# A change to a kernel

A Trainium2 kernel in raw Bass. Each change is traced through the code before it is run; then its result is given, and at the end why.

## The inputs

From the reference program:

~~~python
D_MODEL = 1024
BATCH = 1
SEQ = 256
DEPTH = 1
GRID_W = 64
CTX_LEN = 256
MIX_W = D_MODEL
GDN_W = MIX_W // 2
GDN_DK = 128
GDN_DV = 128
GDN_HEADS = GDN_W // GDN_DV
SSM_W = MIX_W - GDN_W
SSM_HEADDIM = 64
SSM_HEADS = SSM_W // SSM_HEADDIM
SSM_GROUPS = 2
SSM_STATE = 128
SHORT_CONV = 3
CHUNK = 64
D_FF = ((8 * D_MODEL // 3 + 127) // 128) * 128
FFN_CONV = 3
EPS = 1e-6
GDN_SPLITS = (GDN_HEADS * GDN_DK, GDN_HEADS * GDN_DK, GDN_HEADS * GDN_DV, GDN_W, 2 * GDN_HEADS, 2 * GDN_HEADS)
SSM_SPLITS = (SSM_W, SSM_W, SSM_GROUPS * SSM_STATE, SSM_GROUPS * SSM_STATE, 2 * SSM_HEADS)
IN_DIM = sum(GDN_SPLITS) + sum(SSM_SPLITS)
GDN_CONV_CH = 2 * GDN_HEADS * GDN_DK + GDN_HEADS * GDN_DV
SSM_CONV_CH = SSM_W + 2 * SSM_GROUPS * SSM_STATE
HEAD_DIM = 64
MIX_WIDTH = D_MODEL
A_HEADS = MIX_WIDTH // (2 * HEAD_DIM)
A_KV_HEADS = max(1, A_HEADS // 4)
B_HEADS = MIX_WIDTH // HEAD_DIM - A_HEADS
A_WIDTH = A_HEADS * HEAD_DIM
A_KV_WIDTH = A_KV_HEADS * HEAD_DIM
TOP_K = 2
def setup_inputs(seed=0):
    out = dict(first_inputs(seed))
    for name, value in second_inputs(seed + 1).items():
        if name != "x":
            out[name + "_2"] = value
    return out
def setup_inputs(seed=0):
    import zlib
    import numpy as np
    out = dict(_drawn_inputs(seed))
    spreads = {}
    factors = {'ffn_conv_b': 3.762,
     'q_norm_g_2': 3.066,
     'k_norm_g_2': 4.416,
     'out_norm_a_g_2': 11.465,
     'out_norm_b_g_2': 11.508,
     'router_group_b_2': 12.219,
     'router_expert_b_2': 22.27,
     'final_norm_g_2': 7.333,
     'norm2_g_2': 4.668}
    for name, (base, spread) in spreads.items():
        noise = np.random.default_rng([zlib.crc32(name.encode()), seed]).standard_normal(out[name].shape)
        drawn = base * np.exp(spread * noise) if base else spread * noise
        out[name] = jnp.asarray(drawn.astype(out[name].dtype))
    for name, factor in factors.items():
        out[name] = (out[name] * factor).astype(out[name].dtype)
    return out
~~~

## The kernel

This version passes the check below. Parts that the changes do not touch are left out, as marked.

~~~python
import math
from contextlib import ExitStack
import concourse.bass as bass
from concourse import mybir
P = 128
D = 1024
L = 256
T = L // P
KD = D // P
EPS = 1e-6
GH, SH, SG, SP_ = 4, 8, 2, 64
FF = 2816
KF = FF // P
ARENA = 28560
NE, DE, SLOT = 32, 512, 64
NPAIR = NE // 2
EXTRA = 8
NU = NE + EXTRA
HD = 64
SCALE = HD ** -0.5
LEVELS = 7
GRID = 64
WQ, WK, WV, WZG = 0, 512, 1024, 1536
WZS, WXS, WBC = 2064, 2576, 3088
ROWS = {}
# ... lines 26 to 30 left out
NROWS = 3 * P
assert _at <= NROWS
RV = {}
# ... lines 34 to 37 left out
NRV = _at
CO = {}
# ... lines 40 to 44 left out
NCO = _at
def build(nc, ap, out):
    f32, i32 = mybir.dt.float32, mybir.dt.int32
    ACT, ALU, AX = mybir.ActivationFunctionType, mybir.AluOpType, mybir.AxisListType.X
    MUL, ADD, SUB = ALU.mult, ALU.add, ALU.subtract
    stack = ExitStack()
    with stack:
        sems = {}
        def S(name):
            if name not in sems:
                sems[name] = stack.enter_context(nc.semaphore(name))
            return sems[name]
        ring = stack.enter_context(nc.sbuf_tensor("ring", [P, 6 * 4096], f32))
        A = stack.enter_context(nc.sbuf_tensor("arena", [P, ARENA], f32))
        units = stack.enter_context(nc.sbuf_tensor("units", [P, NU + 2], i32))
        ps = [stack.enter_context(nc.psum_tensor(f"bank{i}", [P, 512], f32)) for i in range(8)]
        top = [0]
        def take(n, at=None):
            a = top[0] if at is None else at
            if at is None:
                top[0] += n
            assert a + n <= ARENA, (a, n)
            return A[:, a:a + n]
        co = take(NCO)
        C = lambda k, n: co[:, CO[k]:CO[k] + n]
# ... lines 70 to 74 left out
        V = lambda k, i, n=1: col[:, ROWS[k] + i:ROWS[k] + i + n]
        rowv = take(NRV)
        R = lambda k, n: rowv[:, RV[k]:RV[k] + n]
# ... lines 78 to 85 left out
        def lay(at, n):
            assert F0 + at + n <= ARENA, (at, n)
            return A[:, F0 + at:F0 + at + n]
        def tiles(v, t):
            return v.rearrange("p (t n) -> p t n", t=t)
# ... lines 91 to 93 left out
        BN, Z = tiles(lay(10752, 1024), 4), tiles(lay(11776, 2048), 2)
        hT, ctx = tiles(lay(13824, 4096), KD), tiles(lay(17920, 2048), 2)
        St = lay(13824, 1024).rearrange("p (d h e) -> p d h e", d=2, h=4)
        ht = tiles(lay(14848, 1024), 2)
# ... lines 98 to 105 left out
        def scratch(at, n):
            return ring[:, 4 * 4096 + at:4 * 4096 + at + n]
# ... lines 108 to 114 left out
        csil = tiles(scratch(7696, 256), KD)
        wsm = tiles(lay(20960, 256), KD)
        arow = [lay(21216, 512), yoff]
        junk0 = scratch(4096, 1024)
# ... lines 119 to 149 left out
        SL, GT = tiles(lay(2824, 2 * (NU + 2)), 2), tiles(lay(2912, 2 * (NU + 2)), 2)
# ... lines 151 to 173 left out
        SQ_AT = (5, 7, 9, 11, 20, 21)
        def kq_block(n):
            return kT[:, n, :] if n < 4 else qT[:, 2 * n - 8:2 * n - 6, :].rearrange("p h t -> p (h t)")
        def tile_of(u, d):
            step = u % 2
            return (step if d == 0 else 1 - step) + (2 if u < 2 else 0)
        def pieces(u, l):
            if u < 2:
                return {1: [(0, "e")], 5: [(1, "e")]}.get(l, [])
            return {1: [(0, "a")], 2: [(0, "b")], 3: [(0, "e"), (0, "c")], 4: [(1, "a")], 5: [(1, "b")],
                    6: [(1, "e"), (1, "c")]}.get(l, [])
        def prepare(u, l):
            if u >= 4 or (u < 2 and l in (3, 6)):
                return []
            return [(u, 1 if l < 4 else 0, "gnk"[(l - 1) % 3])]
        STEPS = [(0, 1, "g"), (0, 0, "g"), (0, 1, "n"), (0, 0, "n")] + \
                [st for u in range(1, 4) for l in range(1, LEVELS) for st in prepare(u, l)]
        def step(u, d, kind):
            return STEPS.index((u, d, kind)) + 1
        def prep_bank(u, d, kind):
            return pA[d] if (u, kind) == (0, "n") else pD[d]
        def last_step(u, d):
            return step(u, d, "k" if u >= 2 else "n")
        def heads(v, n, e):
            return v.rearrange("p (h e) -> p h e", h=n, e=e)
        def wide(v, n):
            return v.unsqueeze(2).to_broadcast([P, v.shape[1], n])
        def each(v, h):
            return v.unsqueeze(1).to_broadcast([P, h, v.shape[1]])
        def rope(kind, t):
            at = CO["rope"] + (kind * T + t) * 2 * HD
            return co[:, at:at + HD], co[:, at + HD:at + 2 * HD]
        def slot(s):
            return ring[:, s * 4096:(s + 1) * 4096]
        chunks = []
        def cols(w, c0, n):
            return (lambda s: slot(s)[:, 0:KD * n].rearrange("p (k n) -> p k n", k=KD),
                    w[:, c0:c0 + n].rearrange("(k p) n -> p k n", p=P))
        def rows(w, k0, nk):
            return (lambda s: slot(s)[:, 0:nk * D].rearrange("p (k n) -> p k n", k=nk),
                    w[k0 * P:(k0 + nk) * P, :].rearrange("(k p) n -> p k n", p=P))
        def add(view, done, value):
            chunks.append((view, done, value))
            return len(chunks) - 1
        ada_ch = [add(cols(ap["w_ada"], 512 * i, 512), "rows_ps", i + 1) for i in range(4)]
        proj_ch = []
        PROJ = (WK, WV, WXS, WBC, WQ, WZG, WZS)
        PEND = (4, 8, 12, 16, 20, 22, 24)
# ... lines 222 to 227 left out
        for c in range(6):
            n = min(512, FF - 512 * c)
            ga_ch.append(add(cols(ap["w_gate"], 512 * c, n), "gate_ps", min(4 * c + 4, KF)))
            up_ch.append(add(cols(ap["w_up"], 512 * c, n), "up_ps", min(4 * c + 4, KF)))
        dn_ch = [add(rows(ap["w_down"], 4 * c, min(4, KF - 4 * c)), "down_ps", c + 1 if c < 5 else 9) for c in range(6)]
        IN2 = ((0, 512), (512, 256), (768, 512), (1280, 512), (1792, 512))
        in2_ch = [add(cols(ap["w_in2"], c0, n), "in2_ps", 2 * i + 2) for i, (c0, n) in enumerate(IN2)]
        wo2_ch = [add(cols(ap["w_out2"], 512 * c, 512), "wo2_ps", 2 * c + 2) for c in range(2)]
        NCH = len(chunks)
        base = [len(range(s, NCH, 4)) for s in range(4)] + [0, 0]
        def arrived(pe, n):
            pe.wait_ge(S(f"loaded{n % 4}"), 16 * (n // 4 + 1))
            return chunks[n][0][0](n % 4)
        block = stack.enter_context(nc.Block())
        @block.sync
        def _(sp):
# ... lines 244 to 247 left out
            ORDER = (("e_gate", 0), ("e_gate", 1), ("e_up", 0), ("e_up", 1), ("e_down", 0), ("e_down", 1))
            def expert(e, s):
                name = ORDER[s][0]
                nk = 4 if name == "e_down" else KD
                sp.dma_start(slot(s).rearrange("p (o k n) -> p o k n", o=1, k=nk),
                             ap[name][bass.ds(e, 1), :, :].rearrange("o (k p) n -> p o k n", p=P)) \
                    .then_inc(S(f"loaded{s}"), 16)
# ... lines 255 to 260 left out
            def load_pair(p, e):
                for s, (sem, n) in enumerate((("eg_ps", 1), ("eg_ps", 1), ("eu_ps", 1), ("eu_ps", 1),
                                              ("yn_ps", 2), ("yn_ps", 2))):
                    sp.wait_ge(S(sem), n * p)
                    expert(e[ORDER[s][1]], s)
# ... lines 266 to 276 left out
        def _(g):
            def mul(o_, a, b):
                return nc.gpsimd.tensor_tensor(o_, a, b, MUL)
            g.dma_start(co, ap["consts"]).then_inc(S("in_consts"), 16)
            g.dma_start(tiles(vecs, 3), ap["vec_rows"].rearrange("(i p) n -> p i n", p=P)).then_inc(S("in_vecs"), 16)
            g.dma_start(rowv, ap["rowv"].to_broadcast([P, NRV])).then_inc(S("in_rest"), 16)
            g.dma_start(wsm, ap["w_small"].rearrange("(k p) n -> p k n", p=P)).then_inc(S("in_rest"), 16)
            for n in range(6):
                g.wait_ge(S("item_silu"), n + 1 if n < 4 else 20)
# ... lines 286 to 297 left out
                    mul(Ws[:, :, :], Ws[:, :, :], each(mask[d], 8)).then_inc(S("ws_mask"), 1)
                    if n > 1:
                        g.wait_ge(S("yd_ps"), n - 1)
                    mul(heads(xdt, 8, SP_), heads(xsN[:, t, :], 8, SP_),
                        wide(dtv[:, t, 12 * d + 4:12 * d + 12], SP_)).then_inc(S("xdt_ready"), 1)
                if kind == "e":
                    n = 2 * u + d + 1
                    if n > 1:
                        g.wait_ge(S("hs_ps"), n - 1)
                    mul(heads(xde, 8, SP_), heads(xsN[:, t, :], 8, SP_),
                        wide(dtkd[:, t, 12 * d + 4:12 * d + 12], SP_)).then_inc(S("xde_ready"), 1)
            def strip(u, d, l):
                mul(Mn[d][l % 2], NTu[u % 2][d], each(lvl[d][l], 4)).then_inc(S(f"mn{d}"), 1)
            for d in range(2):
                g.wait_ge(S("prep"), step(0, d, "n"))
                strip(0, d, 0)
            for d in range(2):
                strip(0, d, 1)
            for u in range(4):
                for l in range(1, LEVELS):
                    if l + 1 < LEVELS:
                        for d in range(2):
                            g.wait_ge(S(f"p_ps{d}"), u * LEVELS + l)
                            if l == 1:
                                g.wait_ge(S(f"x{d}"), u * LEVELS + 1)
                            strip(u, d, l + 1)
                    for d, kind in pieces(u, l):
                        piece(u, d, kind)
                if u < 3:
                    for d in range(2):
                        g.wait_ge(S(f"p_ps{d}"), (u + 1) * LEVELS)
                        g.wait_ge(S("prep"), step(u + 1, d, "n"))
                        strip(u + 1, d, 0)
                    for d in range(2):
                        t = tile_of(u, d)
                        g.wait_ge(S(f"mn{d}"), LEVELS * (u + 1))
                        mul(NTu[u % 2][d], heads(kN[:, t, :], 4, P), wide(kd[:, t, 12 * d:12 * d + 4], P)) \
                            .then_inc(S(f"kd{d}"), 1)
                    for d in range(2):
                        strip(u + 1, d, 1)
                        if u >= 1:
                            g.wait_ge(S("prep"), step(u + 1, d, "k"))
                            mul(PTu[(u + 1) % 2][d], PTu[(u + 1) % 2][d], each(mask[d], 4)).then_inc(S(f"pt{d}"), 1)
            g.wait_ge(S("yd_rd"), 4)
            for t in range(T):
                mul(yacc[:, t, :], yacc[:, t, :], Z[:, t, 512:1024]).then_inc(S("y_gated"), 1)
            for i in range(16):
                mul(dg[i], ident, mod[:, (16 if i < 8 else 32) + i, 0:1].to_broadcast([P, P])).then_inc(S("dg"), 1)
            for t in range(T):
                g.wait_ge(S("in2_ev"), 8 + t + 1)
            link_n = 0
            for t in range(T):
                src = pj[:, t, 768:1792]
                s4, r4 = src.rearrange("p (h a e) -> p h a e", h=16, a=2), \
                    rotb[:, t, :].rearrange("p (h a e) -> p h a e", h=16, a=2)
                cos, sin = rope(1, t)
                for a in range(2):
                    mul(r4[:, :, a, :], s4[:, :, 1 - a, :], each(sin[:, 32 * a:32 * a + 32], 16)) \
                        .then_inc(S("pool_rot"), 1)
                link_n += 2
                g.wait_ge(S("pool_rot"), link_n)
                mul(heads(src, 16, HD), heads(src, 16, HD), each(cos, 16)).then_inc(S("pool_rot"), 1)
                link_n += 1
                g.wait_ge(S("pool_rot"), link_n)
                nc.gpsimd.tensor_tensor(src, src, rotb[:, t, :], ADD).then_inc(S("rot_b"), 1)
            g.wait_ge(S("pv_ps"), 16)
            g.wait_ge(S("s_exp"), 32)
            g.wait_ge(S("s_max"), 16)
            nc.gpsimd.memset(yN[:, 0:512], 0.0).then_inc(S("yn_a"), 1)
            nc.gpsimd.memset(yN[:, 512:1024], 0.0).then_inc(S("yn_v"), 1)
            nc.gpsimd.memset(gselT, 0.0).then_inc(S("gt_ev"), 1)
        @block.scalar
        def _(a):
            act = nc.scalar.activation
            a.dma_start(craw, ap["cc"]).then_inc(S("in_c"), 16)
            a.dma_start(x, ap["x"].rearrange("(t p) n -> p t n", p=P)).then_inc(S("in_x"), 16)
            a.dma_start(ctx, ap["ctx"].rearrange("(t p) n -> p t n", p=P)).then_inc(S("in_ctx"), 16)
            a.wait_ge(S("in_c"), 16)
            a.wait_ge(S("v_early"), 1)
            act(csil[:, :, 0:2], craw, ACT.Silu).then_inc(S("c_silu"), 1)
            def rows_copy(j):
                a.wait_ge(S("rows_ps"), j + 1)
                if j >= 2:
                    a.wait_ge(S("fold_ps"), j - 1)
                act(arow[j % 2], ps[2 * (j % 2)][:, :], ACT.Copy).then_inc(S("rows_ev"), 1)
            def rms(k, srcs, space, ready=None):
                for i, s in enumerate(srcs):
                    if k == 0 and i in (0, 2):
                        a.wait_ge(S("in_ctx" if i else "in_x"), 16)
                    if k or i:
                        a.wait_ge(S("rms_sq"), (2 + 2 * k if k else 0) + i)
                    if ready:
                        a.wait_ge(S("x_step"), ready[i])
                    act(space, s, ACT.Square, accum_out=stat[:, i:i + 1]).then_inc(S("rms_sq"), 1)
                a.wait_ge(S("rms_mean"), k + 1)
                act(rstd[:, 0:len(srcs)], stat[:, 0:len(srcs)], ACT.Sqrt).then_inc(S("rms_root"), 1)
            rms(0, [x[:, 0, :], x[:, 1, :], ctx[:, 0, :], ctx[:, 1, :]], junk0)
            for j in range(4):
                rows_copy(j)
            a.wait_ge(S("mod"), 1)
            for k in range(0, KD, 2):
                a.wait_ge(S("ht_ps"), k + 1)
                b = ps[4 + k % 4]
                act(hT[:, k, 0:L], b[:, 0:L], ACT.Identity, scale=scale1[:, k, 0:1], bias=mod[:, k, 0:1])
                act(hT[:, k, L:2 * L], b[:, L:2 * L], ACT.Identity, scale=scale1[:, k, 1:2],
                    bias=mod[:, k, 1:2]).then_inc(S("ht_ev"), 1)
            def silu_item(i):
                n, _, _, dest = item(i)
                a.wait_ge(S("conv_v"), i + 1)
                if 7 <= i < 12:
                    a.wait_ge(S("tr_ps"), i - 6)
                act(dest, cconv[i % 2][:, 0:n], ACT.Silu).then_inc(S("item_silu"), 1)
            def k_rows(i):
                a.wait_ge(S("tr_ps"), 10 + i + 1)
                act(kN[:, :, i * P:(i + 1) * P], tiles(ps[6 + i % 2][:, :], 4), ACT.Copy).then_inc(S("kn_ev"), 1)
            rows_copy(4)
            for i in range(24):
                b = ps[4 + i % 2]
                if i in (4, 8, 12, 16, 20, 22):
                    rows_copy(4 + (4, 8, 12, 16, 20, 22).index(i) + 1)
                if i < 20:
                    n, taps, wb, _ = item(i)
                    if i >= 2:
                        a.wait_ge(S("item_silu"), i - 1)
                    a.wait_ge(S("item_ps"), i + 1)
                    act(cconv[i % 2][:, 0:n], b[:, 0:n], ACT.Identity, scale=col[:, taps[1]:taps[1] + 1],
                        bias=0.0 if wb is None else col[:, wb:wb + 1]).then_inc(S("conv_a"), 1)
                    if i >= 1:
                        silu_item(i - 1)
                    if i == 19:
                        silu_item(19)
                else:
                    j = i - 20
                    a.wait_ge(S("item_ps"), i + 1)
                    act(Z[:, j % 2, 512 * (j // 2):512 * (j // 2) + 512], b[:, :], ACT.Silu).then_inc(S("z_ev"), 1)
                    k_rows(j)
                if i in SQ_AT:
                    n = SQ_AT.index(i)
                    a.wait_ge(S("sq_ps"), n + 1)
                    if n >= 2:
                        a.wait_ge(S("kq_norm"), n - 1)
                    act(root[n % 2], ps[3][:, :], ACT.Sqrt, scale=1.0 if n < 4 else float(P),
                        bias=C("eps", 4)[:, 0:1] if n < 4 else C("eps", 4)[:, 1:2]).then_inc(S("kq_root"), 1)
                if i == 21:
                    a.wait_ge(S("exp_arg"), 1)
                    act(gtmp[:, :, :], gtmp[:, :, :], ACT.Exp).then_inc(S("exp_done"), 1)
                    a.wait_ge(S("exp_done"), 1)
                    act(beta[:, :, :], beta[:, :, :], ACT.Exp)
                    act(nega, R("alog", 24), ACT.Exp)
                    act(gtmp[:, :, :], gtmp[:, :, :], ACT.Ln, bias=C("eps", 4)[:, 2:3]).then_inc(S("exp_done"), 1)
            rows_copy(11)
            rows_copy(12)
            a.wait_ge(S("exp_arg"), 2)
            act(egc[:, :, :], gc[:, :, :], ACT.Exp)
            act(etot[:, :, :], etot[:, :, :], ACT.Exp)
            act(kd[:, :, :], kd[:, :, :], ACT.Exp).then_inc(S("exp_done"), 1)
            def decays(u, d, kind):
                if kind == "g":
                    a.wait_ge(S("prep"), step(u, d, "g"))
                    act(E[d], E[d], ACT.Exp).then_inc(S(f"e_exp{d}"), 1)
            for st in STEPS[:2]:
                decays(*st)
            for u in range(4):
                for l in range(1, LEVELS):
                    for d in range(2):
                        a.wait_ge(S(f"p_ps{d}"), u * LEVELS + l + 1)
                        act(Pv[d], tiles(pA[d][:, :], 4), ACT.Copy).then_inc(S(f"p_ev{d}"), 1)
                        if l >= 2:
                            a.wait_ge(S(f"xt_ps{d}"), u * (LEVELS - 2) + l - 1)
                            act(XT[d], tiles(pC[d][:, :], 4), ACT.Copy).then_inc(S(f"xt_ev{d}"), 1)
                    for d, kind in pieces(u, l):
                        if kind == "c":
                            a.wait_ge(S("ws_arg"), 2 * (2 * (u - 2) + d + 1))
                            act(Ws[:, :, :], Ws[:, :, :], ACT.Exp).then_inc(S("ws_exp"), 1)
                    for st in prepare(u + 1, l):
                        decays(*st)
            for t in range(T):
                a.wait_ge(S("y_gated"), t + 1)
                act((xdt, xde)[t], yacc[:, t, :], ACT.Square, accum_out=stat[:, 8 + t:9 + t]).then_inc(S("y_sq"), 1)
            for n, (c0, c1) in enumerate(((8, 10), (0, 8))):
                a.wait_ge(S("mean"), n + 1)
                act(rstd[:, c0:c1], stat[:, c0:c1], ACT.Sqrt).then_inc(S("root"), 1)
            def columns(nth, dest, scale, bias=None):
                for k in range(KD):
                    a.wait_ge(S("cols_ps"), nth * KD + k + 1)
                    act(dest[:, k, :], ps[2 + k % 2][:, 0:L], ACT.Identity, scale=scale(k),
                        bias=0.0 if bias is None else bias(k)).then_inc(S("cols_ev"), 1)
            columns(0, mixT, lambda k: V("mixg", k))
            rms(1, [x[:, 0, :], x[:, 1, :]], junk, (3, 4))
            columns(1, hT2, lambda k: scale2[:, k:k + 1], lambda k: mod[:, 24 + k, 0:1])
            a.dma_start(fng1, ap["fng"].to_broadcast([P, D])).then_inc(S("in_rows"), 16)
            a.dma_start(fng2, ap["fng2"].to_broadcast([P, D])).then_inc(S("in_rows"), 16)
            a.dma_start(n2row, ap["n2row"].to_broadcast([P, D])).then_inc(S("in_rows"), 16)
            a.dma_start(bias, ap["bias"].rearrange("(t p) n -> p t n", p=P)).then_inc(S("in_rows"), 16)
            def ffn_silu(b):
                a.wait_ge(S("f_taps"), b + 1)
                if b >= 2:
                    a.wait_ge(S("f_hid"), b - 1)
                act(fs[b % 2], fa[b % 2], ACT.Silu).then_inc(S("f_silu"), 1)
            for b in range(KF):
                if b >= 2:
                    a.wait_ge(S("f_silu"), b - 1)
                a.wait_ge(S("gate_ps"), b + 1)
                act(fa[b % 2], ps[b % 2][:, 0:L], ACT.Identity, scale=V("fconv", 4 * KF + b),
                    bias=V("fconvb", b)).then_inc(S("f_mid"), 1)
                if b >= 1:
                    ffn_silu(b - 1)
            ffn_silu(KF - 1)
            rms(2, [x[:, 0, :], x[:, 1, :]], junk, (6, 8))
            rms(3, [x[:, 0, :], x[:, 1, :]], junk, (9, 10))
            columns(2, uT, lambda k: V("n1b", k))
            for i, (c0, n) in enumerate(IN2):
                for t in range(T):
                    j = 2 * i + t
                    a.wait_ge(S("in2_ps"), j + 1)
                    act(pj[:, t, c0:c0 + n], ps[4 + j % 4][:, 0:n], ACT.Copy).then_inc(S("in2_ev"), 1)
            a.wait_ge(S("mean"), 3)
            act(rstd[:, 0:20], stat[:, 0:20], ACT.Sqrt).then_inc(S("root"), 1)
            for i in range(13):
                a.wait_ge(S("qt_ps"), i + 1)
                act(qkT[0:HD, 2 * i:2 * i + 2, :], ps[i % 2][0:HD, :].rearrange("p (h t) -> p h t", h=2),
                    ACT.Copy).then_inc(S("qt_ev"), 1)
            def prob_rows(h):
                a.wait_ge(S("pt_ps"), h + 1)
                if h >= 2:
                    a.wait_ge(S("pv_ps"), h - 1)
                act(prT[h % 2], ps[2 + h % 2][:, :].rearrange("p (k t q) -> p k t q", k=2, t=2),
                    ACT.Copy).then_inc(S("pt_ev"), 1)
            for h in range(16):
                a.wait_ge(S("s_max"), h + 1)
                if h >= 2:
                    a.wait_ge(S("pt_ps"), h - 1)
                for t in range(T):
                    src = ps[h % 2][:, t * L:(t + 1) * L] if h < 8 else sc[h % 2][:, t, :]
# ... lines 532 to 543 left out
            rms(4, [x[:, 0, :], x[:, 1, :]], junk, (13, 14))
            columns(3, u2T, lambda k: V("n2b", k))
            a.wait_ge(S("exp_arg"), 3)
            act(ra[0][:, :, 0:4], ra[0][:, :, 0:4], ACT.Exp)
# ... lines 548 to 551 left out
            def pair(p):
                a.wait_ge(S("eg_ps"), p + 1)
                act(sg, ps[5][:, :], ACT.Silu).then_inc(S("sg"), 1)
                a.wait_ge(S("hidT_ps"), p + 1)
                act(hidT, tiles(ps[5][:, :], 4), ACT.Copy).then_inc(S("hidT_ev"), 1)
                a.wait_ge(S("gather_ps"), p + 2)
                act(xsel[:, 0:4, :], tiles(ps[6][:, :], 4), ACT.Copy).then_inc(S("xsel_a"), 1)
                a.wait_ge(S("yn_ps"), 2 * p + 1)
                act(yN[:, 0:512], ps[5][:, :], ACT.Copy).then_inc(S("yn_a"), 1)
# ... lines 561 to 567 left out
        def _(v):
            tt, ts, stt = nc.vector.tensor_tensor, nc.vector.tensor_scalar, nc.vector.scalar_tensor_tensor
            n = [0]
            def link(ins):
                n[0] += 1
                ins.then_inc(S("dve"), 1)
                v.wait_ge(S("dve"), n[0])
            def rms(k, width=2):
                v.wait_ge(S("rms_sq"), 4 + 2 * k)
                ts(stat[:, 0:width], stat[:, 0:width], 1.0 / D, EPS, MUL, ADD).then_inc(S("rms_mean"), 1)
                v.wait_ge(S("rms_root"), k + 1)
                link(nc.vector.reciprocal(rstd[:, 0:width], rstd[:, 0:width]))
# ... lines 580 to 592 left out
            for k in range(1, KD, 2):
                v.wait_ge(S("ht_ps"), k + 1)
                for c in range(2):
                    ins = ts(hT[:, k, c * L:(c + 1) * L], ps[4 + k % 4][:, c * L:(c + 1) * L],
                             scale1[:, k, c:c + 1], mod[:, k, c:c + 1], MUL, ADD)
                ins.then_inc(S("ht_v"), 1)
            def rows_out(r):
                v.wait_ge(S("tr_ps"), r + 1)
                dest = vN[:, :, r * P:(r + 1) * P] if r < 4 else xsN[:, :, (r - 4) * P:(r - 3) * P] if r < 8 \
                    else BN[:, :, (r - 8) * P:(r - 7) * P]
                nc.vector.tensor_copy(dest, tiles(ps[6 + r % 2][:, :], 4)).then_inc(S("tr_ev"), 1)
            def kq_unit(n):
                v.wait_ge(S("kq_root"), n + 1)
                link(nc.vector.reciprocal(root[n % 2], root[n % 2]))
                tt(kq_block(n), kq_block(n), root[n % 2], MUL).then_inc(S("kq_norm"), 1)
# ... lines 608 to 624 left out
            v.wait_ge(S("v_early"), 2)
            v.wait_ge(S("in_rest"), 32)
            link(tt(gx[:, :, 0:24], gx[:, :, 0:24], each(R("dtb", 24), 4), ADD))
            link(ts(gtmp[:, :, :], gx[:, :, 0:24], -1.0, None, MUL))
# ... lines 629 to 690 left out
            def first(u, d):
                return u == 2
# ... lines 693 to 709 left out
            def level0(u):
                for d in range(2):
                    v.wait_ge(S(f"mn{d}"), u * LEVELS + 1)
                    v.wait_ge(S(f"p_ps{d}"), u * LEVELS + 1)
                    tt(X[d], tiles(pD[d][:, :], 4), each(ident, 4), ADD)
                    tt(XT[d], Mn[d][0], each(ident, 4), ADD).then_inc(S(f"x{d}"), 1)
# ... lines 716 to 738 left out
                def decay_state(d):
                    link(tt(St[:, d, :, :], St[:, d, :, :], wide(etot[:, tile_of(u, d), 12 * d:12 * d + 4], P), MUL))
# ... lines 741 to 788 left out
            def residual(name, order, gain, before):
                for i, (bank, t, c) in enumerate(order):
                    v.wait_ge(S(name), before + i + 1)
                    xs = x[:, t, 512 * c:512 * c + 512]
                    if gain is None:
                        tt(xs, xs, ps[bank][:, :], ADD).then_inc(S("x_step"), 1)
                    else:
                        link(tt(tmpx[i % 2], ps[bank][:, :], gain[:, 512 * c:512 * c + 512], MUL))
                        tt(xs, xs, tmpx[i % 2], ADD).then_inc(S("x_step"), 1)
# ... lines 798 to 801 left out
            def ffn_hid(b):
                v.wait_ge(S("f_silu"), b + 1)
                v.wait_ge(S("up_ps"), b + 1)
                tt(hid[:, b, :], fs[b % 2], ps[2 + b % 2][:, 0:L], MUL).then_inc(S("f_hid"), 1)
# ... lines 806 to 855 left out
            def over_sum(h):
                v.wait_ge(S("s_exp"), 2 * h + 2)
                link(nc.vector.reciprocal(sm[:, h, :], sm[:, h, :]))
                for t in range(T):
                    ins = ts(pr[h % 2][:, t, :], pr[h % 2][:, t, :], sm[:, h, t:t + 1], None, MUL)
                ins.then_inc(S("pr"), 1)
# ... lines 862 to 893 left out
            def one_hot(dst, src, top, w):
                e1 = ra[4][:, :, 0:w]
                link(nc.vector.tensor_reduce(top, src, AX, ALU.max))
                link(tt(e1, src, wide(top, w), ALU.is_equal))
                link(tt(e1, e1, each2(desc[:, 0:w]), MUL))
                link(nc.vector.tensor_reduce(rs[:, 7, :], e1, AX, ALU.max))
                link(tt(dst, e1, wide(rs[:, 7, :], w), ALU.is_equal))
            def each2(row):
                return row.unsqueeze(1).to_broadcast([P, 2, row.shape[1]])
# ... lines 903 to 950 left out
            LINKS = 3
            m = [0]
            def chain(ins, p=0):
                m[0] += 1
                ins.then_inc(S("dve_loop"), 1)
                v.wait_ge(S("dve_loop"), p * LINKS + m[0])
# ... lines 957 to 965 left out
                link(nc.vector.tensor_copy(b_[:, 0:w], a_[:, 0:w]))
                link(tt(b_[:, w:96], a_[:, w:96], a_[:, 0:96 - w], ADD))
                a_, b_ = b_, scanB if b_ is scanA else scanA
            link(ts(a_, a_, float(NE - 1), None, ADD))
            link(tt(a_, a_, over, MUL))
            p3 = place.rearrange("p (u n) -> p u n", u=EXTRA)
            link(tt(p3, each(a_, EXTRA), wide(iota[:, NE:NU], 96), ALU.is_equal))
            p4 = place.rearrange("p (u b e) -> p u b e", u=EXTRA, b=3)
            link(tt(ofexp, p4[:, :, 0, :], p4[:, :, 1, :], ADD))
            link(tt(ofexp, ofexp, p4[:, :, 2, :], ADD))
            link(nc.vector.tensor_reduce(blk.rearrange("p u b -> p (u b)"),
                                         place.rearrange("p (n e) -> p n e", e=NE), AX, ADD))
            link(ts(unitB, blk[:, :, 0], float(SLOT), None, MUL))
            link(stt(unitB, blk[:, :, 1], 2.0 * SLOT, unitB, MUL, ADD))
            link(stt(unitB, blk[:, :, 2], 3.0 * SLOT, unitB, MUL, ADD))
            link(tt(pick, ofexp, each(iota[:, 0:NE], EXTRA), MUL))
            link(nc.vector.tensor_reduce(unitE, pick, AX, ADD))
            for t in range(T):
                link(tt(pick, ofexp, each(el[:, t, :], EXTRA), MUL))
                link(nc.vector.tensor_reduce(SL[:, t, NE:NU], pick, AX, ADD))
                link(ts(SL[:, t, NE:NU], SL[:, t, NE:NU], -1.0, None, ADD))
                link(tt(SL[:, t, NE:NU], SL[:, t, NE:NU], unitB, SUB))
                link(tt(pick, ofexp, each(oh1[:, t, :], EXTRA), MUL))
                link(nc.vector.tensor_reduce(GT[:, t, NE:NU], pick, AX, ADD))
            link(nc.vector.tensor_copy(units[:, 0:NE], iota[:, 0:NE]))
            link(nc.vector.tensor_copy(units[:, NE:NU], unitE))
            for r in range(4):
                link(ts(cnt[:, 33 + r:34 + r], cnt[:, 32:33], float(2 * r), None, ALU.is_gt))
            link(nc.vector.tensor_reduce(cnt[:, 37:38], cnt[:, 33:37], AX, ADD))
            ts(units[:, NU:NU + 1], cnt[:, 37:38], float(NPAIR), None, ADD).then_inc(S("count_ready"), 1)
            def pair(p):
                v.wait_ge(S("sg"), p + 1)
                v.wait_ge(S("eu_ps"), p + 1)
                tt(hidN, sg, ps[4][:, :], MUL).then_inc(S("hid"), 1)
                v.wait_ge(S("gather_ps"), p + 2)
                nc.vector.tensor_copy(xsel[:, 4:8, :], tiles(ps[7][:, :], 4)).then_inc(S("xsel_v"), 1)
                v.wait_ge(S("yn_ps"), 2 * p + 2)
                nc.vector.tensor_copy(yN[:, 512:1024], ps[4][:, :]).then_inc(S("yn_v"), 1)
                v.wait_ge(S("gt_ps"), p + 1)
                nc.vector.tensor_copy(gselT, ps[6][:, 0:256]).then_inc(S("gt_ev"), 1)
            v.wait_ge(S("gsel"), 1)
            v.wait_ge(S("gather_ps"), 1)
            selection(chain, 2, False, "sel")
            assert m[0] == LINKS
            pair(0)
            v.wait_ge(S("count_ready"), 1)
            npairs = v.value_load(units[0:1, NU:NU + 1], min_val=NPAIR, max_val=NU // 2)
            with v.Fori(1, npairs) as p:
                m[0] = 0
                v.wait_ge(S("sel"), p + 1)
                selection(lambda ins: chain(ins, p), 2 * p, True, "gsel")
                v.wait_ge(S("gsel"), p + 1)
                selection(lambda ins: chain(ins, p), 2 * p + 2, False, "sel")
                assert m[0] == LINKS
                pair(p)
            for t in range(T):
                for c in range(2):
                    v.wait_ge(S("sc_ps"), 2 * t + c + 1)
                    xs = x[:, t, 512 * c:512 * c + 512]
                    tt(xs, xs, ps[2 * t + c][:, :], ADD).then_inc(S("x_step"), 1)
            rms(5)
            v.wait_ge(S("x_step"), 18)
            for t in range(T):
                stt(x[:, t, :], x[:, t, :], rstd[:, t:t + 1], fng2, MUL, MUL).then_inc(S("out_ready"), 1)
        @block.tensor
        def _(pe):
            mm, tr = nc.tensor.matmul, nc.tensor.transpose
            def rows(j, left, right):
                if j >= 2:
                    pe.wait_ge(S("rows_ev"), j - 1)
                for m in range(2):
                    for g in range(4):
                        ins = mm(ps[2 * (j % 2)][32 * g:32 * g + 32, :], left(2 * g + m), right(2 * g + m),
                                 start=(m == 0), stop=(m == 1), tile_position=(0, 32 * g))
                ins.then_inc(S("rows_ps"), 1)
            def fold(j, at, n):
                pe.wait_ge(S("rows_ev"), j + 1)
                for b in range(4):
                    ins = mm(ps[1][:, at + b * n:at + (b + 1) * n], arow[j % 2][:, b * P:(b + 1) * P],
                             C("fold", 32)[:, 0:n], start=True, stop=True)
                ins.then_inc(S("fold_ps"), 1)
            def ada(i):
                w = arrived(pe, ada_ch[i])
                j = i if i < 4 else i + 1
                rows(j, lambda k: csil[:, k, :], lambda k: w[:, k, :])
                if i == 5:
                    pe.wait_ge(S("v_early"), 2)
                if i not in (0, 4):
                    ada_fold(i - 1)
            def ada_fold(i):
                fold(i if i < 4 else i + 1, 8 * i, 2)
            def h_block(k):
                if k >= 4:
                    ht_read(k - 4)
                for t in range(4):
                    ins = tr(ps[4 + k % 4][:, t * P:(t + 1) * P], xn[:, t, k * P:(k + 1) * P], ident)
                ins.then_inc(S("ht_ps"), 1)
            def ht_read(k):
                pe.wait_ge(S("ht_v" if k % 2 else "ht_ev"), k // 2 + 1)
            pe.wait_ge(S("c_silu"), 1)
            ada(0)
            pe.wait_ge(S("in_consts"), 16)
            ada(1)
            pe.wait_ge(S("in_vecs"), 16)
            for i in range(3):
                ins = tr(ps[3][:, i * P:(i + 1) * P], vecs[:, i * P:(i + 1) * P], ident)
            ins.then_inc(S("one_ps"), 1)
            pe.wait_ge(S("xh"), 4)
            for k in range(4):
                h_block(k)
            ada(2)
            ada(3)
            ada_fold(3)
            for k in range(4, KD):
                h_block(k)
            for k in range(KD - 2, KD):
                ht_read(k)
            pe.wait_ge(S("in_rest"), 32)
            rows(4, lambda k: wsm[:, k, :], lambda k: hT[:, k, :])
            def rows_in(i):
                r = i - 4
                pe.wait_ge(S("item_silu"), i + 1)
                if r >= 2:
                    pe.wait_ge(S("tr_ev"), r - 1)
                src = item(i)[3]
                for t in range(4):
                    ins = tr(ps[6 + r % 2][:, t * P:(t + 1) * P], src[:, t * P:(t + 1) * P], ident)
                ins.then_inc(S("tr_ps"), 1)
            for i in range(24):
                if i in (0, 4, 8, 12, 16, 20, 22):
                    c = PEND.index(min(e for e in PEND if e > i))
                    if i:
                        ada(3 + c)
                    if i == 4:
                        fold(4, 128, 32)
                    w = arrived(pe, proj_ch[c])
                    first_item = i
                if 2 <= i < 22:
                    pe.wait_ge(S("conv_v"), i - 1)
                elif i >= 22:
                    pe.wait_ge(S("z_ev"), i - 21)
                if i < 20:
                    n = item(i)[0]
                    j = i - first_item
                    if PROJ[c] == WBC:
                        j = i - 12
                    for k in range(KD):
                        ins = mm(ps[4 + i % 2][:, 0:n], w[:, k, j * P:(j + 1) * P], hT[:, k, 0:n],
                                 start=(k == 0), stop=(k == KD - 1))
                else:
                    t = i % 2
                    for k in range(KD):
                        ins = mm(ps[4 + i % 2][:, :], hT[:, k, t * P:(t + 1) * P], w[:, k, :],
                                 start=(k == 0), stop=(k == KD - 1))
                ins.then_inc(S("item_ps"), 1)
                if 6 <= i < 16:
                    rows_in(i - 2)
                if i in SQ_AT:
                    n = SQ_AT.index(i)
                    pe.wait_ge(S("sq_ready"), n + 1)
                    if n >= 1:
                        pe.wait_ge(S("kq_root"), n)
                    mm(ps[3][:, :], ones, sqb[n % 2], start=True, stop=True).then_inc(S("sq_ps"), 1)
                if i >= 20:
                    r = i - 20
                    pe.wait_ge(S("kq_norm"), r + 1)
                    if r < 2:
                        pe.wait_ge(S("tr_ev"), 9 + r)
                    else:
                        pe.wait_ge(S("kn_ev"), r - 1)
                    for t in range(4):
                        ins = tr(ps[6 + r % 2][:, t * P:(t + 1) * P], kT[:, r, t * P:(t + 1) * P], ident)
                    ins.then_inc(S("tr_ps"), 1)
            ada(10)
            ada(11)
            ada_fold(11)
            pe.wait_ge(S("v_early"), 3)
            pe.wait_ge(S("kq_root"), 6)
            pe.wait_ge(S("rows_ev"), 13)
            for t in range(4):
                for d in range(2):
                    mm(ps[2][:, t * 24 + d * 12:t * 24 + d * 12 + 12], mask[d], G[:, t, d * 12:d * 12 + 12],
                       start=True, stop=True)
            mm(ps[2][:, 128:224], ones, G[:, :, :].rearrange("p t n -> p (t n)"), start=True, stop=True) \
                .then_inc(S("one_ps"), 1)
            for t in range(T):
                for g in range(2):
                    ins = mm(pD[0][:, (2 * t + g) * P:(2 * t + g + 1) * P], BT[:, g, t * P:(t + 1) * P],
                             CT[:, g, t * P:(t + 1) * P], start=True, stop=True)
            ins.then_inc(S("one_ps"), 1)
            pe.wait_ge(S("gates"), 1)
            pe.wait_ge(S("mod"), 2)
            pe.wait_ge(S("state0"), 1)
            pe.wait_ge(S("kn_ev"), 4)
            pe.wait_ge(S("kq_norm"), 6)
            def sums_over(bank, t, c):
                d = 0 if c < 12 else 1
                for h in range(4):
                    ins = mm(bank[:, h * P:(h + 1) * P], G[:, t, c + h:c + h + 1].to_broadcast([P, P]), mask[d],
                             start=True, stop=True)
                return ins
            def piece(u, d, kind):
                t, c = tile_of(u, d), 12 * d + 4
                if kind in "ab":
                    m = 2 * (2 * (u - 2) + d) + (1 if kind == "b" else 0)
                    if kind == "a" and d == 1 and u < 3:
                        pe.wait_ge(S("prep"), last_step(u + 1, 1))
                    if kind == "a" and m:
                        pe.wait_ge(S("yd_rd"), 2 * (u - 2) + d)
                    if kind == "a":
                        pe.wait_ge(S("h_ready"), 2 * u + (0 if d == 0 else 1))
                    else:
                        pe.wait_ge(S("ws_arg"), m)
                    sums_over(pD[d], t, c + (4 if kind == "b" else 0)).then_inc(S("wg_ps"), 1)
                elif kind == "e":
                    m = 2 * u + d
                    if u < 2 and d == 1:
                        pe.wait_ge(S("prep"), last_step(u + 1, 1))
                    if m >= 2:
                        pe.wait_ge(S("h_ready"), m - 1 if u < 2 else m)
                    if u >= 2:
                        pe.wait_ge(S("ws_arg"), 2 * (2 * (u - 2) + d + 1))
                        for g in range(2):
                            ins = mm(pD[d][:, g * L:(g + 1) * L], CT[:, g, t * P:(t + 1) * P],
                                     ht[:, d, g * L:(g + 1) * L], start=True, stop=True)
                        ins.then_inc(S("yo_ps"), 1)
                        pe.wait_ge(S("yo_rd"), 2 * (u - 2) + d + 1)
                    pe.wait_ge(S("xde_ready"), m + 1)
                    for g in range(2):
                        ins = mm(pD[d][:, g * L:(g + 1) * L], BN[:, t, g * P:(g + 1) * P],
                                 xde[:, g * L:(g + 1) * L], start=True, stop=True)
                    ins.then_inc(S("hs_ps"), 1)
                else:
                    pe.wait_ge(S("h_ready"), 2 * u + d + 1)
                    pe.wait_ge(S("ws_ready"), 2 * (u - 2) + d + 1)
                    pe.wait_ge(S("xdt_ready"), 2 * (u - 2) + d + 1)
                    for h in range(8):
                        ins = mm(pD[d][:, h * SP_:(h + 1) * SP_], Ws[:, h, :], xdt[:, h * SP_:(h + 1) * SP_],
                                 start=True, stop=True)
                    ins.then_inc(S("yd_ps"), 1)
            def four(bank, left, right):
                for h in range(4):
                    ins = mm(bank[:, h * P:(h + 1) * P], left(h), right(h), start=True, stop=True)
                return ins
            def make(u, d, kind):
                t = tile_of(u, d)
                at = slice(t * P, (t + 1) * P)
                bank = prep_bank(u, d, kind)
                if u >= 1:
                    if kind != "g":
                        pe.wait_ge(S("prep"), step(u, d, kind) - 1)
                    elif d == 0 and u < 3:
                        pe.wait_ge(S("h_ready"), 2 * (u - 1) + 1)
                    elif d == 0:
                        pe.wait_ge(S("yd_rd"), 1)
                if kind == "g":
                    ins = sums_over(bank, t, 12 * d)
                else:
                    ins = four(bank, lambda h: kT[:, h, at], lambda h: (kT if kind == "n" else qT)[:, h, at])
                ins.then_inc(S("prep_ps"), 1)
            def level0(u):
                for d in range(2):
                    pe.wait_ge(S(f"mn{d}"), u * LEVELS + 1)
                    pe.wait_ge(S("prep"), last_step(u, d))
                    if u in (1, 2) and d == 1:
                        pe.wait_ge(S("h_ready"), 2 * u)
                    if u == 3 and d == 1:
                        pe.wait_ge(S("yd_rd"), 2)
                    four(pD[d], lambda h: Mn[d][0][:, h, :], lambda h: ident).then_inc(S(f"p_ps{d}"), 1)
            for st in STEPS[:4]:
                make(*st)
            level0(0)
            for u in range(4):
                for l in range(1, LEVELS):
                    for d in range(2):
                        pe.wait_ge(S(f"mn{d}"), u * LEVELS + l + 1)
                        pe.wait_ge(S(f"x{d}"), u * LEVELS + l)
                        if u == 3 and l == 1:
                            pe.wait_ge(S(f"s{d}"), 3)
                        four(pA[d], lambda h: Mn[d][l % 2][:, h, :], lambda h: X[d][:, h, :]) \
                            .then_inc(S(f"p_ps{d}"), 1)
                        if l >= 2:
# ... lines 1248 to 1254 left out
                    for d in range(2):
                        pe.wait_ge(S(f"p_ev{d}"), u * (LEVELS - 1) + l)
                        if u and l == 1:
                            pe.wait_ge(S(f"s{d}"), u if u < 3 else 4)
                        if l >= 2:
                            pe.wait_ge(S(f"xt_ev{d}"), u * (LEVELS - 2) + l - 1)
                        if l < LEVELS - 1:
                            four(pB[d], lambda h: XT[d][:, h, :], lambda h: Pv[d][:, h, :]) \
                                .then_inc(S(f"q_ps{d}"), 1)
                        else:
                            four(pC[d], lambda h: Pv[d][:, h, :], lambda h: XT[d][:, h, :]) \
                                .then_inc(S(f"q_ps{d}"), 1)
                for d in range(2):
                    t = tile_of(u, d)
                    at = slice(t * P, (t + 1) * P)
                    four(pA[d], lambda h: kT[:, h, at], lambda h: St[:, d, h, :]).then_inc(S(f"ks_ps{d}"), 1)
                for d in range(2):
                    pe.wait_ge(S(f"r{d}"), u + 1)
                    pe.wait_ge(S(f"x{d}"), LEVELS * (u + 1))
                    four(pB[d], lambda h: XT[d][:, h, :], lambda h: E[d][:, h, :]).then_inc(S(f"vn_ps{d}"), 1)
                if u < 3:
                    level0(u + 1)
                for d in range(2):
# ... lines 1278 to 1280 left out
                    if u >= 2:
                        pe.wait_ge(S(f"pt{d}"), u - 1)
                        four(pC[d], lambda h: qT[:, h, at], lambda h: St[:, d, h, :])
                        four(pA[d], lambda h: PTu[u % 2][d][:, h, :], lambda h: vnew[d][:, h, :]).then_inc(S(f"o_ps{d}"), 1)
                    if u < 3:
                        pe.wait_ge(S(f"kd{d}"), u + 1)
                        four(pB[d], lambda h: NTu[u % 2][d][:, h, :], lambda h: vnew[d][:, h, :]).then_inc(S(f"s_ps{d}"), 1)
            pe.wait_ge(S("normed"), 4)
            def columns(nth, src):
                for k in range(KD):
                    if k >= 2:
                        pe.wait_ge(S("cols_ev"), nth * KD + k - 1)
                    for t in range(T):
                        ins = tr(ps[2 + k % 2][:, t * P:(t + 1) * P], src(k, t), ident)
                    ins.then_inc(S("cols_ps"), 1)
            columns(0, lambda k, t: (oacc if k < 4 else yacc)[:, t, (k % 4) * P:(k % 4 + 1) * P])
            pe.wait_ge(S("dg"), 16)
            for i in range(16):
# ... lines 1299 to 1302 left out
            def token_rows(bank, w, src, t, n, name, as_normed=False):
                for k in range(KD):
                    if as_normed:
                        pe.wait_ge(S("o_norm"), k + 1)
                    ins = mm(ps[bank][:, 0:n], src[:, k, t * P:(t + 1) * P], w[:, k, :], start=(k == 0),
                             stop=(k == KD - 1))
                ins.then_inc(S(name), 1)
# ... lines 1310 to 1315 left out
            pe.wait_ge(S("xh"), 6)
            columns(1, lambda k, t: xh[:, t, k * P:(k + 1) * P])
            pe.wait_ge(S("cols_ev"), 16)
            for b in range(KF):
# ... lines 1320 to 1355 left out
            pe.wait_ge(S("xh"), 8)
            columns(2, lambda k, t: xh[:, t, k * P:(k + 1) * P])
            pe.wait_ge(S("cols_ev"), 24)
            for i, (c0, n) in enumerate(IN2):
# ... lines 1360 to 1380 left out
            def scores(h):
                qi, ki = (h, 8 + h // 4) if h < 8 else (2 + h, 10 + h)
                if h >= 2:
                    pe.wait_ge(S("s_exp"), 2 * (h - 1))
                for t in range(T):
                    ins = mm(ps[h % 2][:, t * L:(t + 1) * L], qkT[0:HD, qi, t * P:(t + 1) * P], qkT[0:HD, ki, :],
                             start=True, stop=True)
                ins.then_inc(S("s_ps"), 1)
            def prob_rows(h):
                pe.wait_ge(S("pr"), h + 1)
                if h >= 2:
                    pe.wait_ge(S("pt_ev"), h - 1)
                for kt in range(2):
                    for t in range(T):
                        ins = tr(ps[2 + h % 2][:, (2 * kt + t) * P:(2 * kt + t + 1) * P],
                                 pr[h % 2][:, t, kt * P:(kt + 1) * P], ident)
                ins.then_inc(S("pt_ps"), 1)
            def values(h):
                vc = 640 + HD * (h // 4) if h < 8 else 1792 + HD * (h - 8)
                pe.wait_ge(S("pt_ev"), h + 1)
                e0, c0 = HD * (h % 2), L * (h // 2 % 2)
                for kt in range(2):
                    ins = mm(ps[4 + h // 4][e0:e0 + HD, c0:c0 + L], pj[:, kt, vc:vc + HD],
                             prT[h % 2][:, kt, :, :].rearrange("p t q -> p (t q)"), start=(kt == 0), stop=(kt == 1))
                ins.then_inc(S("pv_ps"), 1)
# ... lines 1406 to 1421 left out
            pe.wait_ge(S("xh"), 10)
            columns(3, lambda k, t: xh[:, t, k * P:(k + 1) * P])
            pe.wait_ge(S("cols_ev"), 32)
            pe.wait_ge(S("in_rw"), 16)
# ... lines 1426 to 1437 left out
            def gather(n):
                pe.wait_ge(S("sel"), n)
                for k in range(KD):
                    for t in range(T):
                        ins = mm(ps[6 + k // 4][:, (k % 4) * P:(k % 4 + 1) * P], u2[:, t, k * P:(k + 1) * P],
                                 sel[:, t, :], start=(t == 0), stop=(t == 1))
                ins.then_inc(S("gather_ps"), 1)
            def product(p, bank, s, left, nk, c0, name):
                for j in range(2):
                    if c0 == 0:
                        pe.wait_ge(S(f"loaded{s + j}"), p * 16 + 16 * (base[s + j] + 1))
                w = [slot(s + j).rearrange("p (k n) -> p k n", k=nk) for j in range(2)]
                for k in range(nk):
                    for j in range(2):
                        ins = mm(ps[bank][j * SLOT:(j + 1) * SLOT, :], left[:, k, j * SLOT:(j + 1) * SLOT],
                                 w[j][:, k, c0:c0 + 512], start=(k == 0), stop=(k == nk - 1))
                ins.then_inc(S(name), 1)
            def scatter(p, last):
                pe.wait_ge(S("yn_a"), p + 1)
                pe.wait_ge(S("yn_v"), p + 1)
                pe.wait_ge(S("gt_ev"), p + 1)
                for t in range(T):
                    for c in range(2):
                        ins = mm(ps[2 * t + c][:, :], gselT[:, t * P:(t + 1) * P], yN[:, 512 * c:512 * c + 512],
                                 start=False, stop=last)
                        if last:
                            ins.then_inc(S("sc_ps"), 1)
# ... lines 1465 to 1514 left out
    def inv(dim):
        e = np.arange(0, dim, 2, dtype=np.float32) / np.float32(dim)
        return (np.float32(1.0) / (np.float32(10000.0) ** e)).astype(np.float32)
# ... lines 1518 to 1533 left out
def kernel(**inputs):
# ... lines 1535 to 1537 left out
    v = {n: np.asarray(a) for n, a in inputs.items()}
    r = lambda n: v[n].reshape(-1, P)
    w_in = v["w_in"][0]
    vec = np.concatenate([
# ... lines 1542 to 1544 left out
    vec = np.concatenate([vec, np.zeros((NROWS - vec.shape[0], P), np.float32)], axis=0)
    both = lambda a, b: np.concatenate([a[0, 0], b[0, 0], a[0, 1], b[0, 1]])
    rowv = np.concatenate([
        both(v["gdn_dt_bias"], v["ssm_dt_bias"]), both(v["gdn_A_log"], v["ssm_A_log"]), v["ssm_D"][0],
# ... lines 1549 to 1564 left out
    ap = {n: nc.dram_tensor("in_" + n, a.shape, mybir.dt.from_np(a.dtype), kind="ExternalInput").ap()
          for n, a in arrays.items()}
    out = nc.dram_tensor("out", (L, D), mybir.dt.float32, kind="ExternalOutput").ap()
# ... lines 1568 to 1571 left out
~~~

## The check

Each version is built for the chip and then run in the instruction-level simulator with its race detector on. The run must end, and the outputs must be finite and agree with the reference within bounds. A version can fail by a data race, a semaphore race, a deadlock, NaN or inf, wrong values, a read of memory that it has not written, or a refusal by the build. The simulator fills memory that was never written with NaN and refuses most reads of bytes that still belong to an earlier tile.

## Change 1, to the kernel above

~~~diff
--- before.py
+++ after.py
@@ -410,9 +410,10 @@
             def k_rows(i):
                 a.wait_ge(S("tr_ps"), 10 + i + 1)
                 act(kN[:, :, i * P:(i + 1) * P], tiles(ps[6 + i % 2][:, :], 4), ACT.Copy).then_inc(S("kn_ev"), 1)
-            rows_copy(4)
             for i in range(24):
                 b = ps[4 + i % 2]
+                if i == 2:
+                    rows_copy(4)
                 if i in (4, 8, 12, 16, 20, 22):
                     rows_copy(4 + (4, 8, 12, 16, 20, 22).index(i) + 1)
                 if i < 20:
@@ -1078,10 +1079,9 @@
             ada_fold(3)
             for k in range(4, KD):
                 h_block(k)
-            for k in range(KD - 2, KD):
-                ht_read(k)
-            pe.wait_ge(S("in_rest"), 32)
-            rows(4, lambda k: wsm[:, k, :], lambda k: hT[:, k, :])
+            def gate_rows():
+                pe.wait_ge(S("in_rest"), 32)
+                rows(4, lambda k: wsm[:, k, :], lambda k: hT[:, k, :])
             def rows_in(i):
                 r = i - 4
                 pe.wait_ge(S("item_silu"), i + 1)
@@ -1110,6 +1110,8 @@
                     if PROJ[c] == WBC:
                         j = i - 12
                     for k in range(KD):
+                        if i == 0 and k >= 4:
+                            ht_read(k)
                         ins = mm(ps[4 + i % 2][:, 0:n], w[:, k, j * P:(j + 1) * P], hT[:, k, 0:n],
                                  start=(k == 0), stop=(k == KD - 1))
                 else:
@@ -1118,6 +1120,8 @@
                         ins = mm(ps[4 + i % 2][:, :], hT[:, k, t * P:(t + 1) * P], w[:, k, :],
                                  start=(k == 0), stop=(k == KD - 1))
                 ins.then_inc(S("item_ps"), 1)
+                if i == 1:
+                    gate_rows()
                 if 6 <= i < 16:
                     rows_in(i - 2)
                 if i in SQ_AT:
~~~

### Trace

1. The hunks, in diff order.
 - Scalar engine: `rows_copy(4)` leaves the spot before the item loop and is called inside it at `i == 2`. It touches `arow[0]`, `ps[0]`, `rows_ps`, `fold_ps` and `rows_ev`.
 - Tensor engine: the loop `for k in range(KD - 2, KD): ht_read(k)` goes. The wait `in_rest >= 32` and `rows(4, ...)` are wrapped in `gate_rows()`. These touch `ht_ev`, `ht_v`, `in_rest`, `wsm`, `hT` and `ps[0]`.
 - Tensor engine, item matmuls: `if i == 0 and k >= 4: ht_read(k)` is added before the matmul of each k.
 - Tensor engine: `gate_rows()` is called after the `item_ps` increment of item 1.

2. `rows_copy(4)` on the scalar queue. It waits `rows_ps >= 5`, then `fold_ps >= 3`, and copies `ps[0]` into `arow[0]`. The fifth `rows_ps` comes from `rows(4)`, which the tensor engine now issues after item 1. Can the scalar engine block something the tensor engine needs first? Scalar trips 0 and 1 need only `item_ps` 1 and 2, both issued before `gate_rows()`. `fold_ps` reaches 3 in `ada(3)` and 4 in `ada_fold(3)`, both earlier still. `gate_rows()` itself needs `in_rest >= 32` (two DMAs of 16) and `rows_ev >= 3`, given by the copies 0 to 2. No cycle here.

3. The later users of `rows_ev`. At tensor `i = 4`, `ada(4)` runs `rows(5)`, which waits `rows_ev >= 4`, and then its fold of j = 3+... : `ada_fold(3)` was done by hand earlier, and `ada` skips it for `i in (0, 4)`. Then `fold(4, 128, 32)` waits `rows_ev >= 5`. The scalar engine gives that fifth increment at its trip 2, before trip 4's `rows_copy(5)`. Trip 2 needs nothing from tensor item 4. The order of `rows_copy` calls is still 4, 5, 6, so the counts keep their meaning.

4. `rows(4)` writes `ps[0]` in four 32-partition strips with `start=(m == 0)`. The last reader of `ps[0]` is the copy of j = 2, covered by `rows_ev >= 3`. It reads `wsm` (covered by `in_rest`) and all of `hT`, whose waits now sit in item 0. Whether another writer reaches the `wsm` bytes between the old and new place depends on item destinations that are left out.

5. Reads of `hT` in item 0. Before the item loop, `h_block(4)` to `h_block(7)` call `ht_read(0)` to `ht_read(3)`, giving `ht_ev >= 1`, `ht_v >= 1`, `ht_ev >= 2`, `ht_v >= 2`. So `hT` columns k = 0 to 3 are complete.
 For k = 4 the new line waits `ht_ev >= 3`, for k = 5 `ht_v >= 3`, for k = 6 `ht_ev >= 4`, for k = 7 `ht_v >= 4`. The writers are the scalar loop over k = 0, 2, 4, 6 and the vector loop over 1, 3, 5, 7, one increment each. Every `hT` read is thus behind its writer. The final increments of both semaphores are seen by the end of item 0, so item 1 and `rows(4)` read complete data.

6. The removed waits had another effect: they also released PSUM banks. `h_block(k)` transposes into `ps[4 + k % 4]`, so k = 4, 5, 6, 7 fill `ps[4]`, `ps[5]`, `ps[6]`, `ps[7]`. The readers are `act(hT[:, k, 0:L], b[:, 0:L], ...)` with `b = ps[4 + k % 4]` for even k, and the vector `ts` for odd k. Item 0 writes `ps[4 + i % 2][:, 0:n]`, that is `ps[4]`. Is the scalar read of `ps[4]` for k = 4 finished before item 0 writes there?

7. The sequence on the tensor queue by hand:
 - `h_block(4)` waits `ht_ev >= 1`, writes `ps[4]`, and `ht_ps` becomes 5.
 - `h_block(5)` waits `ht_v >= 1` and writes `ps[5]`.
 - `h_block(6)` waits `ht_ev >= 2` and writes `ps[6]`.
 - `h_block(7)` waits `ht_v >= 2` and writes `ps[7]`.
 - Item 0: `if i:` skips `ada`, and `arrived(pe, proj_ch[0])` waits on `loaded` of a ring slot.
 - Item 0, k = 0: no `ht_read`; the matmul with `start=True` writes `ps[4]`. The k = 1, 2, 3 matmuls write it too.
 - Item 0, k = 4: only here is `ht_ev >= 3` awaited.
 The scalar instructions for k = 4 start after `ht_ps >= 5` and signal their end with `ht_ev` = 3. The highest `ht_ev` known at the k = 0 matmul is 2, which covers k = 0 and k = 2 only.

8. Could another wait carry that order? `ht_v >= 2` comes from the vector engine after its k = 3 block, which waits only `ht_ps >= 4`; it says nothing of the scalar k = 4 reads. The `loaded` wait comes from a sync-queue DMA. Its slot release for the first projection chunk rests on the chunk table's `rows_ps` value 1 (the ada chunk's last use), a tensor increment from long before. The semaphores the tensor engine used earlier (`rows_ev >= 4` at most, from `ada_fold(3)`) come from copies issued on the scalar queue before its `ht_ps` loop. None of them is later than the `ps[4]` reads of k = 4.

9. In the version before, `ht_read(6)` waited `ht_ev >= 4` before `rows(4)` and so before item 0. Since the scalar queue is strict FIFO, that covered the k = 4 reads of `ps[4]`. The new placement puts the wait for those reads after four writes to their bank. Two scalar activations of 256 columns each read `ps[4]` on all partitions while item 0 may overwrite the same columns. The Trainium skill's PSUM page says a tensor write and a scalar read in one bank and quadrant must be kept apart by a semaphore, or they collide and the read returns wrong data.

10. The other bank: item 1 writes `ps[5]`, last read by the vector engine for k = 5. By then item 0 has waited `ht_v >= 3` and `ht_v >= 4`, so `ps[5]` is free. `ps[6]` and `ps[7]` are next written by `rows_in`, from `i = 6` on, also after those waits. Only `ps[4]` is exposed.

11. Weighing. Semaphore counts and progress hold, and the `hT` reads are covered. The fault is a write-after-read with no edge: item 0's k = 0 to 3 matmuls into `ps[4]` against the scalar reads of `ps[4]` for k = 4. It is unordered on every schedule, so the race detector is expected to report it before any output is compared. Wrong values in `hT` column 4 could follow, but later. The forecast is a data race on the PSUM bank.

Verdict before the run: it fails with a data race (chance of passing: 4 in 100).

### Result

The version failed with a data race.

~~~text
PsumBankConflict: PSUM bank conflict (core 0): PE WRITE(bank4) and the earlier Activation READ(bank4) both use PSUM bank 4, partitions 0-31, and nothing orders them: the earlier instruction is Activation instruction #19 and engine PE is only synchronized with Activation instructions through #17.
Prior Instruction I-506 : ACT Activation out=[dt.float32@arena_set+22552:[[28560, 128], [1, 256]]] in=[dt.float32@bank4_set+256:[[512, 128], [1, 256]], dt.float32@arena_set+3689:[[28560, 128], [1, 1]], dt.float32@arena_set+3785:[[28560, 128], [1, 1]], 0] func=ActivationFunctionType.Identity  update:S[ht_ev]++1
Current Instruction I-3173 :  PE Matmult wait:S[loaded0]>=32 out=[dt.float32@bank4_set:[[512, 128], [1, 512]]] in=[dt.float32@arena_set+20248:[[28560, 128], [1, 512]], dt.float32@ring_set:[[24576, 128], [1, 128]]] start_tensor_calc=True stop_tensor_calc=False tile_size=(128, 128) tile_position=(0, 0) 
~~~

## Trying a fix

Steps 6 to 9 found it. `I-3173` is item 0's first matmul into `bank4`; `I-506` is the first half of the scalar k = 4 read, Activation #19, while PE is synchronized only through #17. The repair must supply `ht_ev >= 3` before the k = 0 matmul, because that matmul is the first write to `ps[4]`.

~~~diff
--- before.py
+++ after.py
@@ -1080,4 +1080,5 @@
             for k in range(4, KD):
                 h_block(k)
+            ht_read(4)
             def gate_rows():
                 pe.wait_ge(S("in_rest"), 32)
@@ -1111,5 +1112,5 @@
                         j = i - 12
                     for k in range(KD):
-                        if i == 0 and k >= 4:
+                        if i == 0 and k >= 5:
                             ht_read(k)
                         ins = mm(ps[4 + i % 2][:, 0:n], w[:, k, j * P:(j + 1) * P], hT[:, k, 0:n],
~~~

`ht_read(4)` waits `ht_ev >= 3` after `h_block(7)` and before item 0, so both k = 4 activations have left `ps[4]`. The waits for k = 5 to 7 stay inside item 0 and cover `hT` and `ps[5]`. No count changes, and the scalar k = 4 step needs only `ht_ps >= 5`, so no cycle arises. The remaining risk is that a left-out placement reuses the `wsm` bytes before the delayed `rows(4)` reads them. Chance of passing: 82 in 100.

The patched version passed the check.

The run confirms that `ht_read(4)` ahead of item 0 closes the race and that no second fault appears in the simulator; the patched version was not run on a chip. The patch cures the fault and gives up only the overlap of item 0's first four matmuls with the scalar k = 4 reads. "`I-506` is the first half" is false: `bank4_set+256` is the second, columns L to 2L. "the first write to `ps[4]`" holds only within item 0, after `h_block(4)`.

## Why change 1 failed

The deciding rule comes from the Trainium skill's PSUM page: a tensor write and a scalar read of one bank and quadrant need an order, and on the chip an actual overlap gives wrong reads and `PSUM_COLLISION`. Before the change `ht_read(6)`, `ht_ev >= 4`, supplied that order ahead of item 0: the removed waits both completed `hT` and freed the banks that `h_block` fills.

The trace in hindsight. Steps 6 and 7 decided it and hold. Step 2 is false in "Scalar trips 0 and 1 need only `item_ps` 1 and 2": trip 1 also calls `silu_item(0)`, which waits `conv_v >= 1`, and the lines that give `conv_v` are left out. The pass of the patched version, which keeps the moved `gate_rows()` and `rows_copy(4)`, settles in the simulator that doubt, the one about `wsm` in step 4, and the exposure of `ps[5]` to `ps[7]` in step 10. Step 8 used the chunk order, partly left out; `loaded0>=32` in the message agrees with it.

To carry over. When a wait is moved later, to sit just before the data it guards is read, check whether it also released a PSUM bank or other memory that an instruction between the old place and the new one overwrites, and compare the count known at the first such write with the count that the last reader gives.
